# A change to a kernel

A Trainium2 kernel in raw Bass. Each change is traced through the code before it is run; then its result is given, and at the end why.

## The inputs

From the reference program:

~~~python
D_MODEL = 1024
BATCH = 1
SEQ = 256
DEPTH = 2
CHUNK = 64
HEAD_DIM = 64
N_Q_HEADS = 8
N_KV_HEADS = 2
ATTN_WIDTH = N_Q_HEADS * HEAD_DIM
KV_WIDTH = N_KV_HEADS * HEAD_DIM
WINDOW = 128
WINDOW_CHUNKS = WINDOW // CHUNK
ROPE_DIM = HEAD_DIM // 4
ROPE_THETA = 500000.0
CONV_WIDTH = D_MODEL // 2
CONV_KERNEL = 31
SSM_WIDTH = D_MODEL // 2
SSM_GROUP = 16
SSM_GROUPS = SSM_WIDTH // SSM_GROUP
SSM_STATE = 64
N_BRANCH = 3
D_FF = -(-8 * D_MODEL // (3 * 256)) * 256
EPS = 1e-6
DT_MIN = 1e-3
DT_MAX = 1e-1
NEG_INF = -1e30
OFF_K = ATTN_WIDTH
OFF_V = OFF_K + KV_WIDTH
OFF_CA = OFF_V + KV_WIDTH
OFF_CB = OFF_CA + CONV_WIDTH
OFF_SU = OFF_CB + CONV_WIDTH
OFF_G = OFF_SU + SSM_WIDTH
IN_WIDTH = OFF_G + N_BRANCH * D_MODEL
kernel_name = "hybrid_swa_conformer_s5_adaln_trunk"
~~~

The reference program's inputs, by name, type and shape:

~~~text
x: float32 [1, 256, 1024]
c: float32 [1, 1024]
positions: int32 [1, 256]
w_mod: float32 [2, 1024, 6144]
b_mod: float32 [2, 6144]
norm1_g: float32 [2, 1024]
w_in: float32 [2, 1024, 5376]
attn_sinks: float32 [2, 8]
w_attn_o: float32 [2, 512, 1024]
conv_dw_w: float32 [2, 31, 512]
conv_dw_b: float32 [2, 512]
conv_ln_g: float32 [2, 512]
conv_ln_b: float32 [2, 512]
conv_pw_w: float32 [2, 512, 1024]
ssm_a_re: float32 [2, 32, 64]
ssm_a_im: float32 [2, 32, 64]
ssm_log_dt: float32 [2, 32]
ssm_b_re: float32 [2, 32, 64, 16]
ssm_b_im: float32 [2, 32, 64, 16]
ssm_c_re: float32 [2, 32, 16, 64]
ssm_c_im: float32 [2, 32, 16, 64]
ssm_d: float32 [2, 512]
ssm_glu_a: float32 [2, 512, 1024]
ssm_glu_b: float32 [2, 512, 1024]
w_out: float32 [2, 1024, 1024]
norm2_g: float32 [2, 1024]
w_ffn_in: float32 [2, 1024, 5632]
w_ffn_out: float32 [2, 2816, 1024]
final_norm_g: float32 [1024]
~~~

## The kernel

This version passes the check below. Parts that the changes do not touch are left out, as marked.

~~~python
from contextlib import ExitStack
import numpy as np
import concourse.bass as bass
from concourse import mybir
ALU = mybir.AluOpType
ACT = mybir.ActivationFunctionType
F32 = mybir.dt.float32
F32R = mybir.dt.float32r
I32 = mybir.dt.int32
AX_X = mybir.AxisListType.X
P = 128
D = 1024
T = 256
DEPTH = 2
DK = D // P
# ... lines 16 to 25 left out
GROUP = 16
# ... lines 27 to 29 left out
FK = DFF // P
# ... lines 31 to 56 left out
NAMES = block_names()
NB = len(NAMES)
AT = {name: i for i, name in enumerate(NAMES)}
# ... lines 60 to 62 left out
    kind, n = name
    return TILES if kind in SINGLE or kind in PAIRED and n % 2 else 1
UNIT0 = [sum(n_units(NAMES[j]) for j in range(i)) for i in range(NB + 1)]
UNITS = UNIT0[NB]
NF = FK // 2
WIDE = range(AT[("glb", 0)], AT[("wo", 0)])
def plan_banks():
    bank_of, before, owner = {}, {}, {}
# ... lines 71 to 73 left out
        for i, (kind, n) in enumerate(NAMES):
# ... lines 75 to 96 left out
SCORES_AT = {19 + 3 * r: r for r in range(4)}
PROBS_AT = {t + PROBS_LAG: r for t, r in SCORES_AT.items()}
ATTEND_AT = {t + PROBS_LAG + 1: r for t, r in SCORES_AT.items()}
# ... lines 100 to 108 stand in the diff
BEFORE_NORM = (AT[("wo", 3)], NB - 1)
MIX_TURN_AT = {2 * AT[("cp", 1)] + 1: (0, 1), 2 * AT[("wo", 0)]: (2,), 2 * AT[("wo", 0)] + 1: (3,)}
PREP_AT = AT[("fg", 1)]
ACC_AT = {i: (1, ng, NORM_MODS + n) for ng, places in enumerate(((41, 42, 43, 44, 46, 47), (53, 56, 58, 59, 61, 62)))
          for n, i in enumerate(places)}
# ... lines 114 to 120 stand in the diff
C_SPREAD_AT = [{3: 0, 4: 1}, {PREP_AT + 15: 0, PREP_AT + 17: 1}]
TAPS_AT = [11, 2 * (PREP_AT + 19)]
DECAY_AT = [12, 2 * (PREP_AT + 20)]
# ... lines 124 to 148 left out
    for mi in range(1, DEPTH * NB):
# ... lines 150 to 152 left out
    count, slot_of, landed, after = [0] * N_RAW, {}, {}, {}
# ... lines 154 to 177 left out
class Steps:
    def __init__(self, sem):
        self.sem, self.n = sem, 0
    def __call__(self, ins):
        self.n += 1
        ins.then_inc(self.sem, 1)
        return self.n
def trunk(nc, A, out):
    with ExitStack() as ctx:
        def sb(name, shape, dt=F32):
            return ctx.enter_context(nc.sbuf_tensor(name, shape, dt))
        def sem(name):
            return ctx.enter_context(nc.semaphore(name))
        bank = [ctx.enter_context(nc.psum_tensor(f"bank{n}", [P, 512], F32)) for n in range(8)]
        b_mod, b_y = bank[2], bank[3]
        b_z = bank[4:8]
        b_out = bank[4:6]
        b_s, b_t = bank[6], bank[7]
        raw = [sb(f"raw{n}", [P, 2048]) for n in range(N_RAW)]
        whi = [sb(f"whi{n}", [P, 2048], F32R) for n in range(N_HI)]
# ... lines 198 to 205 stand in the diff
        blo = sb("blo", [P, 4, T], F32R)
        blx = sb("blx", [P, 2 * STEPS * CT * P])
# ... lines 208 to 226 left out
        tmp = sb("tmp", [P, 2, T])
# ... lines 228 to 234 left out
        ident = sb("ident", [P, P])
        ones = sb("ones", [P, P])
# ... lines 237 to 254 left out
        bn = yc[:, 0:2, :].rearrange("p a (s i) -> p a s i", i=GROUP)
# ... lines 256 to 280 left out
        s_b = [sem(f"b_landed{l}") for l in range(DEPTH)]
# ... lines 282 to 287 left out
        s_hi, s_unit, s_modused, s_modacc = sem("hi_ready"), sem("unit_ready"), sem("mod_weights_used"), sem("mod_accumulated")
        s_lo = {"pool": sem("lo_ready_pool"), "dve": sem("lo_ready_dve")}
        s_dve, s_act = sem("dve_step"), sem("act_step")
        s_out = sem("out_stored")
        ldt_spread, vec_tr, vec_cp, c_tr, silu_c, c_ready = (
            sem(n) for n in "ldt_spread vec_tr vec_cp c_tr silu_c c_ready".split())
        g_row, row_zero, s_bias, mod_row, mod_tr, mod_ready, scale_ready, g_ready = (
            sem(n) for n in "g_row row_zero bias_landed mod_row mod_tr mod_ready scale_ready g_ready".split())
        sq_ready, rb_ready, rms_ready, diag_ready, xt_ready, rinv_spread, rinv_copied, h_full, hhi_ready, hlo_ready = (
            sem(n) for n in "sq_ready rb_ready rms_ready diag_ready xt_ready rinv_spread rinv_copied h_full hhi_ready hlo_ready".split())
        mixed, mixt_ready, wo_read, fo_read, s_final_g = (
            sem(n) for n in "mixed mixt_ready wo_read fo_read final_g_landed".split())
        u_ready, z_ready, z_used, s_ready, y_ready, y_used, ys_hi, ys_lo = (
            sem(n) for n in "u_ready z_ready z_used s_ready y_ready y_used ys_hi ys_lo".split())
        qk_ready, rot_ready, rope_ready, vt_ready, v_ready = (
            sem(n) for n in "qk_ready rot_ready rope_ready vt_ready v_ready".split())
        sc_ready, mx_ready, ex_ready, den_ready, pr_ready, pt_ready, pt_copied, pv_ready, at_copied, at_hi, at_lo = (
            sem(n) for n in "sc_ready mx_ready ex_ready den_ready pr_ready pt_ready pt_copied pv_ready at_copied at_hi at_lo".split())
        sigb_ready, uc_ready, first_tap, conv_ready, csum_ready, mean_ready, cent_ready, csq_ready, cvar_ready, cstd_ready, cnorm_ready, csilu_ready, c_hi, c_lo = (
# ... lines 307 to 314 stand in the diff
            sem(n) for n in "pos_copied rope_ang rope_sin tab_ang tab_sin tab_ready".split())
        wo_half, fin_pool, fin_ready, scaled_pool, fin_act, fin_dve = (
            sem(n) for n in "wo_half fin_pool fin_ready scaled_pool fin_act fin_dve".split())
        w_in, w_ffn_in = A["w_in"], A["w_ffn_in"]
# ... lines 319 to 322 left out
        def turned_x(n, k):
            b = (1, 3, 4, 5) if n and n % 2 == 0 else (4, 5, 6, 7)
            return bank[b[k // 2]][:, (k % 2) * T:(k % 2 + 1) * T]
        def rinv_bank(n):
# ... lines 327 to 332 stand in the diff
        block = ctx.enter_context(nc.Block())
        def spread_gate(eng, l, ng):
            eng.wait_ge(s_ready, 2 * l + 2)
            eng.wait_ge(ys_lo, l + 1)
            eng.wait_ge(g_row, 16 * (2 * l + ng))
            eng.dma_start(g1 if ng == 1 else g2, gate_row[2 * l + ng - 1].rearrange("(o n) -> o n", o=1).to_broadcast([P, D])).then_inc(g_ready, 16)
        def store_gate(eng, l, ng):
            eng.wait_ge(mod_row, 3 * l + ng + 1)
            r = 64 * (ng - 1)
            eng.dma_start(gate_row[2 * l + ng - 1].rearrange("(q n) -> q n", q=2), modrow[r:r + 64:32, :]).then_inc(g_row, 16)
        def small_vectors(eng, l):
            for r0, n, name in ((R_N1, 8, "norm1_g"), (R_N2, 8, "norm2_g"), (R_DWB, 4, "conv_dw_b"),
                                (R_LNG, 4, "conv_ln_g"), (R_LNB, 4, "conv_ln_b"), (R_D, 4, "ssm_d")):
                eng.dma_start(rows[r0:r0 + n, :], A[name][l].rearrange("(r c) -> r c", c=P)).then_inc(s_rows[l], 16)
            for r0, name in ((R_ARE, "ssm_a_re"), (R_AIM, "ssm_a_im")):
                eng.dma_start(rows[r0:r0 + ST, :], A[name][l].rearrange("(s g) n -> s (g n)", g=2)).then_inc(s_rows[l], 16)
            eng.dma_start(ldt[:, :], A["ssm_log_dt"][l].rearrange("(s g) -> s g", g=2)).then_inc(s_rows[l], 16)
# ... lines 350 to 358 stand in the diff
        def load_x(eng):
            for j in range(2):
                eng.dma_start(x[:, j, :], A["x"][0, j * P:(j + 1) * P, :]).then_inc(s_x, 16)
        def load_bias(eng, l, ng):
            eng.dma_start(modrow[0:P:32, :],
                          A["b_mod"][l, ng * MODC:(ng + 1) * MODC].rearrange("(q n) -> q n", q=4)).then_inc(s_bias, 16)
        def late_constants(eng):
            eng.dma_start(rot[:, :], A["c_rot"]).then_inc(s_const2, 16)
            eng.dma_start(posi, A["positions"].to_broadcast([P, T])).then_inc(s_const2, 16)
            eng.dma_start(sink[:, :, :], A["attn_sinks"].rearrange("(o l) q -> o l q", o=1).to_broadcast([P, DEPTH, NQ])).then_inc(s_const2, 16)
        @block.sync
        def _(sp):
            sp.dma_start(crow[:, :], A["c"].rearrange("b (r c) -> (b r) c", c=P)).then_inc(s_c, 16)
            sp.dma_start(ident[:, :], A["c_ident"]).then_inc(s_const, 16)
            sp.dma_start(consts[:, :], A["c_small"]).then_inc(s_const, 16)
            def main(l, i, dst):
# ... lines 375 to 390 left out
                if kind in ("cp", "gla", "glb"):
                    w = A[{"cp": "conv_pw_w", "gla": "ssm_glu_a", "glb": "ssm_glu_b"}[kind]]
                    return [(k4, by_k(w, l)[:, :, n * 512:(n + 1) * 512])]
                if kind in ("fg", "fu"):
                    c0 = n * BC + (DFF if kind == "fu" else 0)
                    return [(k8, by_k(w_ffn_in, l)[:, :, c0:c0 + BC])]
                return [(dst.rearrange("p (k n) -> p k n", k=2), by_k(A["w_ffn_out"], l)[:, 2 * n:2 * n + 2, :])]
            for item in ITEMS:
                if item == ITEMS[1]:
# ... lines 400 to 406 stand in the diff
                was = AFTER.get(item)
                if was and was[0] == "main":
                    e = lo_engine(was[2])
                    sp.wait_ge(s_lo[e], LO_NO[(was[1], was[2])] + 1)
                elif was in ACC_NO:
                    sp.wait_ge(s_modacc, ACC_NO[was] + 1)
                elif was:
                    sp.wait_ge(s_modused, mod_no(was) + 1)
                dst, landed, _ = landed_in(item)
                if item[0] == "mod":
# ... lines 417 to 421 left out
                    if k == 6 and (l, ng) != (0, 0):
                        sp.wait_ge(mod_tr, 3 * l + ng)
                        load_bias(sp, l, ng)
                    sp.dma_start(dst, A["w_mod"][l, k * P:(k + 1) * P, ng * MODC:(ng + 1) * MODC]).then_inc(landed, 16)
                else:
                    if item[1:] == (0, AT[("gc", 3)]) and DEPTH > 1:
                        sp.wait_ge(gl_read, 4)
                        small_vectors(sp, 1)
                        load_taps(sp, 1)
                    for d, src in main(item[1], item[2], dst):
                        sp.dma_start(d, src).then_inc(landed, 16)
# ... lines 433 to 439 stand in the diff
                        spread_gate(sp, DEPTH - 1, 2)
                    if item[1:] == (DEPTH - 1, AT[("fg", 0)]):
                        sp.wait_ge(s_ready, 2 * DEPTH)
                        sp.dma_start(final_g, A["final_norm_g"].rearrange("(o n) -> o n", o=1).to_broadcast([P, D])).then_inc(s_final_g, 16)
            for j, c, done, value in ((0, 0, scaled_pool, 1), (0, 1, fin_act, 1), (1, 1, fin_dve, 1), (1, 0, fin_act, 2)):
                sp.wait_ge(done, value)
                sp.dma_start(out[0, j * P:(j + 1) * P, c * 512:(c + 1) * 512], gates[:, j, c * 512:(c + 1) * 512]).then_inc(s_out, 16)
            sp.wait_ge(s_out, 64)
        @block.tensor
        def _(pe):
            mm = nc.tensor.matmul
# ... lines 451 to 495 left out
            def keep_busy(o, n):
                for _ in range(n):
                    mm(o[:, 0:P], ident[:, :], ones[:, :], start=True, stop=True, skip_group_check=True)
# ... lines 499 to 513 left out
            def spread_rinv(n, t):
# ... lines 515 to 517 left out
                mm(rinv_bank(n)[:, t * P:(t + 1) * P], ones[:, :], rinv[:, t * P:(t + 1) * P], start=True, stop=True,
                   skip_group_check=True).then_inc(rinv_spread, 1)
# ... lines 520 to 625 left out
            def prep_round(l, n):
                b = n - 2
                if b < 0:
                    pe.wait_ge(c_twice, l + 1)
                else:
                    pe.wait_ge(bc_src, 2 * l + b // STEPS + 1)
                if l and n == 0:
                    pe.wait_ge(tap_cp, l + 1)
                elif l:
                    pe.wait_ge(bc_cp, ROUNDS * l + n)
                elif n >= 2:
                    pe.wait_ge(bc_cp, n - 1)
                elif n:
                    pe.wait_ge(mod_ready, 1)
                else:
                    pe.wait_ge(vec_cp, 1)
                for k in range(CT):
                    if b < 0:
                        src = csrc[:, n, k, :]
                    else:
                        t = b % STEPS
                        src = bsrc[b // STEPS][:, ST * t + 4 * k:ST * t + 4 * k + 4, :].rearrange("p s i -> p (s i)")
                    last = nc.tensor.transpose(round_bank(l, n)[:, k * P:(k + 1) * P], src, ident[:, :])
                last.then_inc(bc_tr, 1)
# ... lines 650 to 674 left out
            def main_block(l, i, middle):
                kind, n = NAMES[i]
                mi = l * NB + i
                W, V = whi[mi % N_HI], wlo[mi % N_LO]
                if mi:
# ... lines 680 to 682 left out
                w8 = [w[:, :].rearrange("p (k n) -> p k n", k=DK) for w in (W, V)]
                w4 = [w[:, :].rearrange("p (k n) -> p k n", k=4) for w in (W, V)]
                if n == 0 and kind in ("su", "fg"):
# ... lines 686 to 697 stand in the diff
                                mm(o[:, c * T:(c + 1) * T], w8[1][:, k, c * P:(c + 1) * P], hhi[:, k, :], start=False, stop=False, skip_group_check=True)
                    for k in range(DK):
                        pe.wait_ge(hlo_ready, h0 + k + 1)
                        for c in range(2):
                            last = mm(o[:, c * T:(c + 1) * T], w8[0][:, k, c * P:(c + 1) * P], hlo[:, k, :], start=False, stop=(k == DK - 1),
                                      skip_group_check=True)
                    last.then_inc(s_unit, 1)
                elif kind in SINGLE:
                    if n == 0 and kind != "gla":
                        pe.wait_ge({"ao": at_lo, "cp": c_lo, "glb": ys_lo}[kind], l + 1)
                    for t in range(TILES):
# ... lines 709 to 712 left out
                        last.then_inc(s_unit, 1)
# ... lines 714 to 737 left out
                elif kind == "fo":
                    pe.wait_ge(act_lo, l * NF + n + 1)
                    if n < NF - 2:
# ... lines 741 to 744 left out
                        last.then_inc(s_unit, 1)
                    elif n == NF - 2:
                        for tile in range(3):
                            ffn_out(mi, n, tile)
                            if tile == 1:
                                middle()
                    else:
                        ffn_out(mi, n, 0).then_inc(ffn_sum, 1)
                        ffn_out(mi, n, 1).then_inc(ffn_sum, 1)
                        middle()
# ... lines 755 to 760 stand in the diff
                        for k in range(DK):
                            st = [w[:, k, c * P:(c + 1) * P] for w in w8]
                            last = hi_lo(o[:, c * T:(c + 1) * T], st[0], st[1], hhi[:, k, :], hlo[:, k, :], k == 0, k == DK - 1)
                        if c == 0:
                            middle()
                    last.then_inc(s_unit, 1)
            def small_columns(l):
                pe.wait_ge(s_rows[l], 16 * N_ROWS)
                pe.wait_ge(ldt_spread, l + 1)
                if l:
                    pe.wait_ge(rinv_copied, 2 * l)
# ... lines 772 to 817 left out
            nc.tensor.transpose(b_mod[:, 0:DK], crow[:, :], ident[0:DK, 0:DK]).then_inc(c_tr, 1)
            for k in range(DK):
# ... lines 820 to 827 left out
                    for t in range(TILES):
                        spread_rinv(0, t)
# ... lines 830 to 836 stand in the diff
                if n == 0:
                    return
# ... lines 839 to 878 left out
        def _(pool):
# ... lines 880 to 890 left out
            for l in range(DEPTH):
                for i in range(NB):
                    if lo_engine(i) != "pool":
                        continue
                    mi = l * NB + i
# ... lines 896 to 909 left out
        def _(act):
            step = Steps(s_act)
            fn = nc.scalar.activation
            def halves(ap):
                return ap.rearrange("p (c t) -> p c t", c=2)
# ... lines 915 to 922 left out
            def unit(l, i, n=0):
                act.wait_ge(s_unit, l * UNITS + UNIT0[i] + n + 1)
                return bank[BANK_OF[(l, i, n)]][:, :]
# ... lines 926 to 949 left out
            def norm_hi(n, k0, k1):
                shift = M_SH2 if n % 2 else M_SH1
                for k in range(k0, k1):
                    act.wait_ge(h_full, DK * n + k + 1)
                    fn(hhi[:, k, :], h[:, k, :], ACT.Identity, bias=modv[:, shift + k:shift + k + 1]).then_inc(hhi_ready, 1)
            def rinv_copy(n):
                act.wait_ge(rinv_spread, TILES * (n + 1))
                fn(rinv_rows[:, :], rinv_bank(n)[:, 0:T], ACT.Copy).then_inc(rinv_copied, 1)
            def mix_hi(l, g):
# ... lines 959 to 967 stand in the diff
                fn(pw[:, 4], pw[:, 1], ACT.Sin, scale=PI_LOW).then_inc(prep_sin, 1)
            def round_copy(l, n):
                act.wait_ge(bc_tr, ROUNDS * l + n + 1)
                src = round_bank(l, n)[:, :]
                if n >= 2:
                    a, t = divmod(n - 2, STEPS)
                    fn(bl[:, a, t], src.rearrange("p (c n) -> p c n", c=CT), ACT.Copy).then_inc(bc_cp, 1)
                else:
                    if n == 0:
                        act.wait_ge(ct_zero, l + 1)
                    for g in range(2):
                        r = slice(HEAD * g, HEAD * (g + 1))
                        c = round_bank(l, n)[r, :].rearrange("p (s g o) -> p s g o", s=ST, g=2)[:, :, g, :]
                        fn(ct[r, n, :, GROUP * g:GROUP * (g + 1)], c, ACT.Copy, scale=(1.0, -1.0)[n])
                        last = fn(cc[r, n, :, :], c, ACT.Copy, scale=(1.0, -1.0)[n])
                    last.then_inc(bc_cp, 1)
# ... lines 984 to 1044 left out
            def att_hi(l):
                act.wait_ge(at_copied, 4 * (l + 1))
                act.wait_ge(s_unit, used(l * NB + AT[("gla", 1)]))
                fn(bhi[:, :, :], att, ACT.Copy).then_inc(at_hi, 1)
# ... lines 1049 to 1059 stand in the diff
                last.then_inc(csilu_ready, 1)
                act.wait_ge(csilu_ready, l + 1)
                act.wait_ge(s_unit, used(l * NB + AT[("ao", 1)]))
                fn(bhi[:, :, :], yc[:, :, :], ACT.Copy).then_inc(c_hi, 1)
# ... lines 1064 to 1067 left out
            def post(l, i):
# ... lines 1069 to 1073 left out
                elif kind == "q":
                    fn(qT[:, two, :], halves(unit(l, i)), ACT.Copy).then_inc(qk_ready, 1)
# ... lines 1076 to 1079 left out
                elif kind == "cb":
                    if 2 * l + n:
                        act.wait_ge(uc_ready, 2 * l + n)
                    fn(tmp[:, :, :], halves(unit(l, i)), ACT.Sigmoid).then_inc(sigb_ready, 1)
                elif kind in ("ga", "gc", "gs"):
# ... lines 1085 to 1087 left out
                    for t in range(TILES):
                        act.wait_ge(s_unit, l * UNITS + UNIT0[i] + t + 1)
# ... lines 1090 to 1094 left out
                        fn(gates[:, t, u * 512:(u + 1) * 512], bank[BANK_OF[(l, i - 1, t)]][:, :], ACT.Sigmoid).then_inc(gate_ready, 1)
                elif kind == "glb":
                    for t in range(TILES):
                        b = unit(l, i, t)
                        if n:
# ... lines 1100 to 1110 stand in the diff
                elif kind == "fu":
                    act.wait_ge(act_ready, l * NF + n + 1)
                    if n >= 2:
                        act.wait_ge(s_unit, used(l * NB + AT[("fo", n - 2)]))
                    a = 2 * (n % 2)
                    fn(bhi[:, a:a + 2, :], gate[:, a:a + 2, :], ACT.Copy).then_inc(act_hi, 1)
            def side(l, t):
                if t - 2 in SCORES_AT:
# ... lines 1119 to 1127 left out
                if t in SCORES_AT:
                    softmax_exp(l, SCORES_AT[t])
                if t == ATT_SPLIT_AT:
# ... lines 1131 to 1137 stand in the diff
                for g in MIX_TURN_AT.get(t, ()):
                    mix_hi(l, g)
                if l == 0 and t in ROUND_AT[0]:
                    for n in ROUND_AT[0][t]:
                        round_copy(0, n)
# ... lines 1143 to 1152 left out
            act.dma_start(iota[:, :], A["c_iota"]).then_inc(s_iota, 16)
            act.wait_ge(row_zero, 1)
            load_bias(act, 0, 0)
            act.wait_ge(c_tr, 1)
            fn(cact[:, :], b_mod[:, 0:DK], ACT.Silu).then_inc(silu_c, 1)
# ... lines 1158 to 1169 stand in the diff
                    if i in BEFORE_NORM:
                        fn(unused[:, :], consts[:, 7:8], ACT.Sqrt)
                    if i < NB - 1:
                        hi(l * NB + i + AHEAD)
                    else:
                        for p in range(4):
# ... lines 1176 to 1189 stand in the diff
                                b_spread(nl, B_SPREAD_AT[nl][i])
                            if i in C_SPREAD_AT[nl]:
                                c_spread(nl, C_SPREAD_AT[nl][i])
                    if NAMES[i] == ("wo", 3):
                        rinv_copy(2 * l + 1)
                        norm_hi(2 * l + 1, 0, DK)
# ... lines 1196 to 1204 left out
        def _(dve):
# ... lines 1206 to 1213 left out
            def halves(ap):
                return ap.rearrange("p (c t) -> p c t", c=2)
            def flat(ap):
                return ap[:, :, :].rearrange("p a b -> p (a b)")
            def lo(mi, half=None):
                if mi >= DEPTH * NB or lo_engine(mi % NB) != "dve":
                    return
                dve.wait_ge(s_hi, mi + 1)
                if mi >= N_LO:
                    dve.wait_ge(s_unit, used(mi - N_LO))
                n = slice(0, 2048) if half is None else slice(1024 * half, 1024 * half + 1024)
                part = V.tensor_tensor(wlo[mi % N_LO][:, n], raw[SLOT[("main", *divmod(mi, NB))]][:, n], whi[mi % N_HI][:, n].bitcast(F32),
                                       ALU.subtract)
                if half != 0:
                    part.then_inc(s_lo["dve"], 1)
            def unit(l, i, n=0):
                dve.wait_ge(s_unit, l * UNITS + UNIT0[i] + n + 1)
                return bank[BANK_OF[(l, i, n)]][:, :]
# ... lines 1232 to 1238 left out
            EARLY = ("ao", "cp", "gla", "wo")
# ... lines 1240 to 1246 left out
            def discretize(l):
                a_re, a_im = ssm_a(l)
                k = STEPS + 1
                dve.wait_ge(prep_exp, l + 1)
                step(tt(dr, dt, a_re, ALU.mult))
                then(tt(th, dt, a_im, ALU.mult))
                then(reduce_angle(ang, th, turn))
                then(V.tensor_scalar(turns, ang, 1.0 / TWO_PI, None, ALU.mult))
                steps = bcast(iota[:, NC:NC + k], ST)
                step(tt(pw[:, 0], steps, over_steps(dr).to_broadcast([P, k, ST]), ALU.mult))
                then(tt(pw[:, 1], steps, over_steps(turns).to_broadcast([P, k, ST]), ALU.mult))
                then(V.tensor_scalar(pw[:, 5], pw[:, 1], ROUND, ROUND, ALU.add, ALU.subtract))
                tt(pw[:, 1], pw[:, 1], pw[:, 5], ALU.subtract).then_inc(prep_ang, 1)
                then(tt(d1, a_re, a_re, ALU.mult))
                then(tt(d2, a_im, a_im, ALU.mult))
                then(tt(d1, d1, d2, ALU.add))
                then(V.reciprocal(d2, d1))
            def b_factor(l):
                a_re, a_im = ssm_a(l)
                dve.wait_ge(prep_sin, l + 1)
                then(tt(pw[:, 4], pw[:, 4], pw[:, 4], ALU.mult))
                then(V.tensor_scalar(pw[:, 4], pw[:, 4], -2.0, 1.0, ALU.mult, ALU.add))
                step(tt(p_re, pw[:, 2], pw[:, 4], ALU.mult))
                then(tt(p_im, pw[:, 2], pw[:, 3], ALU.mult))
                nim = p_im[:, 1, :]
                then(V.tensor_scalar(nre, p_re[:, 1, :], 1.0, None, ALU.subtract))
                step(tt(t1, nre, a_re, ALU.mult))
                then(tt(t2, nim, a_im, ALU.mult))
                then(tt(t1, t1, t2, ALU.add))
                then(tt(fre, t1, d2, ALU.mult))
                step(tt(t1, nim, a_re, ALU.mult))
                then(tt(t2, nre, a_im, ALU.mult))
                then(tt(t1, t1, t2, ALU.subtract))
                then(tt(fim, t1, d2, ALU.mult))
                f = [over_steps(x).to_broadcast([P, STEPS, ST]) for x in (fre, fim)]
                g_re, g_im, g = pw[:, 7, 0:STEPS], pw[:, 8, 0:STEPS], pw[:, 0, 0:STEPS]
                step(tt(g_re, p_re[:, 0:STEPS], f[0], ALU.mult))
                then(tt(g, p_im[:, 0:STEPS], f[1], ALU.mult))
                then(tt(g_re, g_re, g, ALU.subtract))
                step(tt(g_im, p_re[:, 0:STEPS], f[1], ALU.mult))
                then(tt(g, p_im[:, 0:STEPS], f[0], ALU.mult))
                then(tt(g_im, g_im, g, ALU.add))
# ... lines 1289 to 1367 left out
            def root(n, t):
                dve.wait_ge(rms_ready, TILES * n + t + 1)
                last = V.reciprocal(rt[:, t:t + 1], rt[:, t:t + 1])
                if n < 2 * DEPTH:
                    then(last)
                    last = V.tensor_scalar(rinv[:, t * P:(t + 1) * P], ident[:, :], rt[:, t:t + 1], None, ALU.mult)
                last.then_inc(diag_ready, 1)
# ... lines 1375 to 1414 left out
            def softmax_norm(l, r):
                dve.wait_ge(ex_ready, 4 * l + r + 1)
                then(V.tensor_tensor(den[:, :], den[:, :], esink[:, :], ALU.add))
                V.reciprocal(rden[:, :], den[:, :]).then_inc(den_ready, 1)
# ... lines 1419 to 1474 left out
                V.tensor_tensor(yc[:, :, :], yc[:, :, :], rows4(mean[:, :], 4), ALU.subtract).then_inc(cent_ready, 1)
            def conv_norm(l):
# ... lines 1477 to 1482 stand in the diff
                dve.wait_ge(ys_hi, l + 1)
# ... lines 1484 to 1491 stand in the diff
                    V.tensor_tensor(uc[:, 2 * n:2 * n + 2, PAD:PAD + T], halves(b), tmp[:, :, :], ALU.mult).then_inc(uc_ready, 1)
                    dve.wait_ge(uc_ready, 2 * l + n + 1)
                elif kind in ("ao", "cp", "gla"):
                    for t in parts:
                        cols = slice(n * 512, (n + 1) * 512)
                        v = 4 * l + 2 * n + t + 1
                        b = unit(l, i, t)
                        if t == 0 and n == 0:
                            dve.wait_ge(gate_ready, 12 * l + {"gla": 4, "ao": 8, "cp": 12}[kind])
                        if kind == "gla":
                            dve.wait_ge(glsig_ready, v)
                            tt(tmp[:, :, :], halves(b), prod[:, 2 * t:2 * t + 2, :], ALU.mult).then_inc(gl_read, 1)
                            dve.wait_ge(gl_read, v)
                            tt(mix[:, t, cols], flat(tmp), gates[:, t, cols], ALU.mult).then_inc(gl_mixed, 1)
                            dve.wait_ge(gl_mixed, v)
                        elif kind == "ao":
                            tt(flat(tmp), b, gates[:, t, cols], ALU.mult).then_inc(ao_read, 1)
# ... lines 1509 to 1515 left out
                elif kind == "wo":
# ... lines 1517 to 1519 left out
                    for p in [p for p in range(5) if PIECES[1][p][1] // 512 == u and PIECES[1][p][0] in parts]:
# ... lines 1521 to 1524 left out
                        else:
                            dve.wait_ge(s_unit, l * UNITS + UNIT0[i] + t + 1)
                        if p == 0:
                            dve.wait_ge(g_ready, 16 * (2 * l + 1))
                        b = b_y if p == 4 else bank[BANK_OF[(l, i - 1, t)]]
                        tt(flat(tmp)[:, 0:c1 - c0], b[:, 0:c1 - c0], g1[:, c0:c1], ALU.mult).then_inc(wo_read, 1)
                        dve.wait_ge(wo_read, v)
                        tt(x[:, t, c0:c1], x[:, t, c0:c1], flat(tmp)[:, 0:c1 - c0], ALU.add).then_inc(x_mid, 1)
                        dve.wait_ge(x_mid, v)
# ... lines 1534 to 1544 stand in the diff
                    dve.wait_ge(g_ready, 16 * (2 * l + 2))
                    for p, (t, c0, c1) in enumerate(PIECES[0]):
                        v = 4 * l + p + 1
                        if p < 3:
                            dve.wait_ge(ffn_sum, 3 * l + p + 1)
                        else:
                            dve.wait_ge(s_unit, used(l * NB + i))
                        tt(flat(tmp), bank[4 + p][:, :], g2[:, c0:c1], ALU.mult).then_inc(fo_read, 1)
                        dve.wait_ge(fo_read, v)
                        tt(x[:, t, c0:c1], x[:, t, c0:c1], flat(tmp), ALU.add).then_inc(x_next, 1)
# ... lines 1555 to 1565 stand in the diff
                            tt(gates[:, 1, c0:c0 + 512], x[:, 1, c0:c0 + 512], final_g[:, c0:c0 + 512], ALU.mult).then_inc(fin_ready, 1)
                        root(2 * l + 2, 1)
            def spread_ldt(l):
                dve.wait_ge(s_rows[l], 16 * N_ROWS)
                V.tensor_copy(ldtr.rearrange("s (g n) -> s g n", g=2), bcast(ldt[:, :], HEAD)).then_inc(ldt_spread, 1)
            def small_vectors_in(l):
# ... lines 1572 to 1575 left out
                V.tensor_copy(ldv[l][:, :], b_y[:, P:P + ST]).then_inc(vec_cp, 1)
            def taps_in(l):
                dve.wait_ge(tap_tr, l + 1)
                V.tensor_copy(tapv[l][:, :, :], b_y[:, 256:384].rearrange("p (c k) -> p c k", c=CT)[:, :, 0:TAPS]).then_inc(tap_cp, 1)
            def side(l, t):
                if l == 0 and t == TAP_COLUMNS_AT:
                    taps_in(0)
# ... lines 1583 to 1589 stand in the diff
                if t in SCORES_AT:
                    softmax_max(l, SCORES_AT[t])
                if t == SSM_Y_AT[l]:
# ... lines 1593 to 1612 left out
                    decay_table(l + 1)
                if t == UC_PAD_AT:
                    dve.wait_ge(bc_tr, ROUNDS * (l + 1))
# ... lines 1616 to 1623 stand in the diff
            spread_ldt(0)
            small_vectors_in(0)
            dve.wait_ge(s_const, 32)
            for t in range(TILES):
                root(0, t)
            dve.wait_ge(s_iota, 16)
            discretize(0)
# ... lines 1631 to 1637 left out
            for l in range(DEPTH):
                for i in range(NB):
# ... lines 1640 to 1644 left out
                    if NAMES[i][0] in EARLY:
                        post(l, i, (0,))
                    side(l, 2 * i + 1)
                    if (l, i) == (0, 2):
                        dve.wait_ge(s_const2, 16 * 3)
# ... lines 1650 to 1655 stand in the diff
                    if l + 1 < DEPTH:
# ... lines 1657 to 1676 stand in the diff
                        lo(l * NB + i + AHEAD, 0)
                        root(2 * l + 1, 1)
                        lo(l * NB + i + AHEAD, 1)
# ... lines 1680 to 1686 stand in the diff
_INS = ("x", "c", "positions", "w_mod", "b_mod", "norm1_g", "w_in", "attn_sinks", "w_attn_o", "conv_dw_w", "conv_dw_b",
        "conv_ln_g", "conv_ln_b", "conv_pw_w", "ssm_a_re", "ssm_a_im", "ssm_log_dt", "ssm_b_re", "ssm_b_im", "ssm_c_re",
# ... lines 1689 to 1709 left out
def kernel(**inputs):
# ... lines 1711 to 1714 left out
    A = {n: nc.dram_tensor(f"in_{n}", a.shape, mybir.dt.from_np(a.dtype), kind="ExternalInput").ap() for n, a in arrays.items()}
# ... lines 1716 to 1719 left out
~~~

## The check

Each version is built for the chip and then run in the instruction-level simulator with its race detector on. The run must end, and the outputs must be finite and agree with the reference within bounds. A version can fail by a data race, a semaphore race, a deadlock, NaN or inf, wrong values, a read of memory that it has not written, or a refusal by the build. The simulator fills memory that was never written with NaN and refuses most reads of bytes that still belong to an earlier tile.

## Change 1, to the kernel above

~~~diff
--- before.py
+++ after.py
@@ -100,9 +100,9 @@
 ATT_SPLIT_AT = 2 * AT[("ga", 0)] + 1
 TAP_COLUMNS_AT = 10
 UC_PAD_AT = 11
-CONV_PIECES = [(19, 20, 22, 23, 25, 27, 28, 30, 31, 33, 35, 36, 38, 39, 41, 43), (14, 15, 19, 20, 22, 24, 26, 28, 30, 31, 33, 35, 37, 39, 41, 43)]
+CONV_PIECES = [(19, 21, 22, 25, 27, 28, 31, 33, 34, 35, 37, 38, 39, 41, 43, 45), (14, 15, 19, 21, 22, 25, 27, 28, 31, 33, 35, 37, 39, 41, 43, 45)]
 CONV_AT = [{t: divmod(n, 8) for n, t in enumerate(ts)} for ts in CONV_PIECES]
-CONV_MEAN_AT, CONV_VAR_AT = 46, 48
+CONV_MEAN_AT, CONV_VAR_AT, CONV_LO_AT = 48, 50, 52
 NORM_MODS = 2
 MOD_AT = {0: {5 + 3 * (n // 2) + n % 2: (1, n) for n in range(DK)} | {19 + 3 * (n // 2) + n % 2: (2, n) for n in range(DK)}}
 MOD_AT[1] = {i: m for i, m in MOD_AT[0].items() if m[0] == 2}
@@ -114,7 +114,7 @@
 SUM_AT = {49: (1, 0), 64: (1, 1)}
 ROUNDS = 2 * STEPS + 2
 B_AT = [{}, {PREP_AT + 2: (0,), PREP_AT + 4: (1,)}]
-ROUND_AT = [{2: (0, 1), 5: (2, 3), 6: (4, 5), 7: (6, 7), 8: (8, 9)}, {2 * (PREP_AT + 5 + n) + 1: (n,) for n in range(ROUNDS)}]
+ROUND_AT = [{5: (2, 3), 6: (4, 5), 7: (6, 7), 8: (8, 9)}, {2 * (PREP_AT + 5 + n) + 1: (n,) for n in range(ROUNDS)}]
 TABLE_AT = [None, 2 * (PREP_AT + 10)]
 POWERS_AT = [[7, 9], [2 * (PREP_AT + 15), 2 * (PREP_AT + 17)]]
 B_SPREAD_AT = [{0: 0, 2: 1}, {PREP_AT + 3: 0, PREP_AT + 5: 1}]
@@ -198,8 +198,8 @@
         wlo = [sb(f"wlo{n}", [P, 2048], F32R) for n in range(N_LO)]
         x = sb("x", [P, TILES, D])
         h = sb("h", [P, DK, T])
-        hhi = sb("hhi", [P, DK, T], F32R)
-        hlo = sb("hlo", [P, DK, T], F32R)
+        hb = sb("hb", [P, DK, 2 * T], F32R)
+        hhi, hlo = hb[:, :, 0:T], hb[:, :, T:2 * T]
         gate = sb("gate", [P, DK, T])
         gates = gate[:, :, :].rearrange("p a b -> p (a b)").rearrange("p (t n) -> p t n", t=TILES)
         bhi = sb("bhi", [P, 4, T], F32R)
@@ -307,8 +307,8 @@
             sem(n) for n in "sigb_ready uc_ready first_tap conv_ready csum_ready mean_ready cent_ready csq_ready cvar_ready cstd_ready cnorm_ready csilu_ready c_hi c_lo".split())
         gate_ready, ao_read, cp_read, glsig_ready, gl_read, gl_mixed = (
             sem(n) for n in "gate_ready ao_read cp_read glsig_ready gl_read gl_mixed".split())
-        x_mid, x_next, silu_ready, act_ready, act_hi, act_lo, ffn_sum = (
-            sem(n) for n in "x_mid x_next silu_ready act_ready act_hi act_lo ffn_sum".split())
+        x_mid, x_next, silu_ready, act_ready, act_hi, act_lo, ffn_sum, ffn_half, ffn_read = (
+            sem(n) for n in "x_mid x_next silu_ready act_ready act_hi act_lo ffn_sum ffn_half ffn_read".split())
         prep_exp, prep_ang, prep_sin, bc_src, bc_tr, bc_cp, ca_ready, kt_ready, kf_zero, kf_ready = (
             sem(n) for n in "prep_exp prep_ang prep_sin bc_src bc_tr bc_cp ca_ready kt_ready kf_zero kf_ready".split())
         pos_copied, rope_ang, rope_sin, tab_ang, tab_sin, tab_ready = (
@@ -327,6 +327,13 @@
             return bank[1 if n == 0 else 3 if n % 2 else 6]
         def round_bank(l, n):
             return b_y if l else (b_y, b_mod)[n % 2]
+        def side_by_side(l, i):
+            return l == DEPTH - 1 and NAMES[i][0] in ("fg", "fu") and NAMES[i] != ("fg", 0)
+        def pair_banks(i):
+            return (bank[0], bank[1]) if NAMES[i][0] == "fg" else (b_mod, b_y)
+        def pair_no(i):
+            kind, n = NAMES[i]
+            return 2 * n - 1 + (kind == "fu")
         gate_row = nc.dram_tensor("gate_row", (2 * DEPTH, D), F32, kind="Internal").ap()
         def x_final(n, p):
             return (x_mid, 5 * (n // 2) + p + 1) if n % 2 else (x_next, 4 * (n // 2 - 1) + p + 1)
@@ -350,9 +357,8 @@
         def load_taps(eng, l):
             for r in ((slice(0, TAPS - 1), slice(TAPS - 1, TAPS)) if l == 0 else (slice(0, TAPS),)):
                 eng.dma_start(taps[l][r, :], A["conv_dw_w"][l][r, :]).then_inc(s_taps[l], 16)
-        def load_b(eng, l):
-            for c, name in enumerate(("ssm_b_re", "ssm_b_im")):
-                eng.dma_start(bn[:, c], A[name][l].rearrange("g n i -> (g n) i").rearrange("(s p) i -> p s i", p=P)).then_inc(s_b[l], 16)
+        def load_b(eng, l, c):
+            eng.dma_start(bn[:, c], A[("ssm_b_re", "ssm_b_im")[c]][l].rearrange("g n i -> (g n) i").rearrange("(s p) i -> p s i", p=P)).then_inc(s_b[l], 16)
         def load_c(eng, l):
             for c, name in enumerate(("ssm_c_re", "ssm_c_im")):
                 eng.dma_start(csrc[:, c, :, 0:HEAD], A[name][l].rearrange("g o n -> (g o) n").rearrange("(s p) n -> p s n", p=P)).then_inc(s_cc[l], 16)
@@ -400,7 +406,7 @@
                     load_x(sp)
                 if item == ("main", 0, 2):
                     load_c(sp, 0)
-                    load_b(sp, 0)
+                    load_b(sp, 0, 0)
                 if item == ("main", 0, 3):
                     late_constants(sp)
                     load_taps(sp, 0)
@@ -433,7 +439,8 @@
                     if item[1] == 0 and DEPTH > 1 and item[2] == AT[("fg", 0)]:
                         sp.wait_ge(c_lo, 1)
                         load_c(sp, 1)
-                        load_b(sp, 1)
+                        load_b(sp, 1, 0)
+                        load_b(sp, 1, 1)
                     if item[1:] == (DEPTH - 1, AT[("fo", 0)]):
                         store_gate(sp, DEPTH - 1, 2)
                     if item[1:] == (DEPTH - 1, AT[("fo", 1)]):
@@ -686,12 +693,16 @@
                     o = unit_bank(l, i)
                     h0 = H_PER_LAYER * l + H0[kind]
                     for k in range(DK):
+                        if mi == 0 and k:
+                            mm(bank[1][:, 0:64], ident[:, :], ones[:, 0:64], start=True, stop=True, skip_group_check=True)
                         pe.wait_ge(hhi_ready, h0 + k + 1)
                         for c in range(2):
                             for w in (w8 if mi else w8[:1]):
                                 mm(o[:, c * T:(c + 1) * T], w[:, k, c * P:(c + 1) * P], hhi[:, k, :], start=(k == 0 and c == 0 and w is w8[0]), stop=False,
                                    skip_group_check=True)
                     if mi == 0:
+                        for r in range(2):
+                            prep_round(0, r)
                         pe.wait_ge(s_lo[lo_engine(0)], LO_NO[(0, 0)] + 1)
                         for k in range(DK):
                             for c in range(2):
@@ -755,6 +766,24 @@
                         ffn_out(mi - 1, n - 1, 3).then_inc(s_unit, 1)
                         ffn_out(mi, n, 2).then_inc(ffn_sum, 1)
                         ffn_out(mi, n, 3).then_inc(s_unit, 1)
+                elif side_by_side(l, i):
+                    o, j = pair_banks(i), pair_no(i)
+                    for c in range(2):
+                        if j == 0 and c == 0:
+                            pe.wait_ge(mod_ready, 3 * DEPTH)
+                            pe.wait_ge(rinv_copied, 2 * DEPTH)
+                        elif j == 1 and c == 0:
+                            pe.wait_ge(silu_ready, NF * l + 1)
+                        elif j > 1:
+                            pe.wait_ge(ffn_read, 2 * (j - 2) + c + 1)
+                        for k in range(DK):
+                            mm(o[c][:, :], w8[0][:, k, c * P:(c + 1) * P], hb[:, k, :], start=(k == 0), stop=False, skip_group_check=True)
+                            last = mm(o[c][:, 0:T], w8[1][:, k, c * P:(c + 1) * P], hhi[:, k, :], start=False, stop=(k == DK - 1),
+                                      skip_group_check=True)
+                        if c == 0:
+                            last.then_inc(ffn_half, 1)
+                            middle()
+                    last.then_inc(s_unit, 1)
                 else:
                     o = unit_bank(l, i)
                     for c in range(2):
@@ -830,7 +859,7 @@
                 if k in (5, 6, 7):
                     keep_busy(bank[0], 4)
             mod_columns(0)
-            keep_busy(bank[0], 10)
+            keep_busy(bank[0], 17)
             def behind_norm(l, i):
                 n = 2 * l + (NAMES[i][0] == "fg")
                 mods = mods_at(l, i)
@@ -959,9 +988,10 @@
                 n, t = divmod(g, TILES)
                 act.wait_ge(mixt_ready, 4 * l + g + 1)
                 fn(hhi[:, 4 * n:4 * n + 4, t * P:(t + 1) * P], (b_s, b_t)[g % 2][:, :].rearrange("p (k q) -> p k q", k=4), ACT.Copy).then_inc(hhi_ready, 1)
-            def prep(l):
+            def prep_dt(l):
                 act.wait_ge(vec_cp, l + 1)
                 fn(small[:, 0, :], ldv[l][:, :], ACT.Exp).then_inc(prep_exp, 1)
+            def prep_steps(l):
                 act.wait_ge(prep_ang, l + 1)
                 fn(pw[:, 2], pw[:, 0], ACT.Exp)
                 fn(pw[:, 3], pw[:, 1], ACT.Sin, scale=2 * PI_LOW)
@@ -1049,11 +1079,13 @@
             def conv_mean(l):
                 act.wait_ge(csum_ready, l + 1)
                 fn(mean[:, :], b_t[:, 0:T], ACT.Copy, scale=1.0 / CW).then_inc(mean_ready, 1)
+            def conv_square(l):
                 act.wait_ge(cent_ready, l + 1)
                 fn(uc[:, :, 0:T], yc[:, :, :], ACT.Square).then_inc(csq_ready, 1)
-            def conv_silu(l):
+            def conv_std(l):
                 act.wait_ge(cvar_ready, l + 1)
                 fn(mean[:, :], b_t[:, T:2 * T], ACT.Sqrt, bias=consts[:, 7:8], scale=1.0 / CW).then_inc(cstd_ready, 1)
+            def conv_silu(l):
                 act.wait_ge(cnorm_ready, l + 1)
                 for c in range(CT):
                     last = fn(yc[:, c, :], yc[:, c, :], ACT.Silu, scale=vec[l][:, R_LNG + c:R_LNG + c + 1], bias=vec[l][:, R_LNB + c:R_LNB + c + 1])
@@ -1100,11 +1132,15 @@
                             act.wait_ge(gl_read, 4 * l + t + 1)
                         fn(prod[:, 2 * t:2 * t + 2, :], halves(b), ACT.Sigmoid).then_inc(glsig_ready, 1)
                 elif kind == "fg":
-                    b = unit(l, i)
-                    if n >= 2:
-                        act.wait_ge(act_lo, l * NF + n - 1)
                     a = 2 * (n % 2)
-                    fn(gate[:, a:a + 2, :], halves(b), ACT.Silu).then_inc(silu_ready, 1)
+                    if side_by_side(l, i):
+                        act.wait_ge(ffn_read, 2 * pair_no(i) + 2)
+                        b = gate[:, a:a + 2, :]
+                    else:
+                        b = halves(unit(l, i))
+                        if n >= 2:
+                            act.wait_ge(act_lo, l * NF + n - 1)
+                    fn(gate[:, a:a + 2, :], b, ACT.Silu).then_inc(silu_ready, 1)
                 elif kind == "wo":
                     for p in {1: (0, 1), 3: (2, 3, 4)}.get(n, ()):
                         mean_square(2 * l + 1, p)
@@ -1131,7 +1167,11 @@
                     att_hi(l)
                 if t == CONV_MEAN_AT:
                     conv_mean(l)
+                if t == CONV_MEAN_AT + 1:
+                    conv_square(l)
                 if t == CONV_VAR_AT:
+                    conv_std(l)
+                if t == CONV_VAR_AT + 1:
                     conv_silu(l)
                 if t == SSM_HI_AT[l]:
                     ssm_hi(l)
@@ -1158,12 +1198,16 @@
             act.wait_ge(s_const, 32)
             for p in range(4):
                 mean_square(0, p)
-            prep(0)
+            prep_dt(0)
+            prep_steps(0)
             table(0)
             rinv_copy(0)
+            load_b(act, 0, 1)
             hi(0)
             norm_hi(0, 0, DK)
             hi(1)
+            for n in range(2):
+                round_copy(0, n)
             for l in range(DEPTH):
                 for i in range(NB):
                     side(l, 2 * i)
@@ -1176,14 +1220,15 @@
                             mean_square(2 * l + 2, p)
                         hi(l * NB + i + AHEAD)
                     side(l, 2 * i + 1)
-                    if l + 1 < DEPTH:
-                        if i == PREP_AT:
-                            prep(l + 1)
-                    if (l, i) == (0, 2):
+                    if l + 1 < DEPTH and i == PREP_AT:
+                        prep_dt(l + 1)
+                    if (l, i) == (0, 3):
                         act.wait_ge(rope_ang, 1)
                         fn(sinr[:, :], tmp[:, 0, :], ACT.Sin)
                         fn(cosr[:, :], tmp[:, 0, :], ACT.Sin, scale=0.5).then_inc(rope_sin, 1)
                     post(l, i)
+                    if l + 1 < DEPTH and i == PREP_AT + 1:
+                        prep_steps(l + 1)
                     if l == 0:
                         for nl in range(DEPTH):
                             if i in B_SPREAD_AT[nl]:
@@ -1477,6 +1522,7 @@
                 dve.wait_ge(cstd_ready, l + 1)
                 then(V.reciprocal(mean[:, :], mean[:, :]))
                 V.tensor_tensor(yc[:, :, :], yc[:, :, :], rows4(mean[:, :], 4), ALU.mult).then_inc(cnorm_ready, 1)
+            def conv_lo(l):
                 dve.wait_ge(c_hi, l + 1)
                 V.tensor_tensor(blo[:, :, :], yc[:, :, :], bhi[:, :, :].bitcast(F32), ALU.subtract).then_inc(c_lo, 1)
             def ssm_lo(l):
@@ -1484,8 +1530,19 @@
                 in_time = "p k (n j) -> p k n j"
                 tt(blo[:, :, :].rearrange(in_time, j=STEPS), ys[:, :, :].rearrange("p k (j n) -> p k n j", j=STEPS),
                    bhi[:, :, :].bitcast(F32).rearrange(in_time, j=STEPS), ALU.subtract).then_inc(ys_lo, 1)
+            def add_sides(l, i, c):
+                kind, n = NAMES[i]
+                if c == 0:
+                    dve.wait_ge(ffn_half, pair_no(i) + 1)
+                else:
+                    dve.wait_ge(s_unit, l * UNITS + UNIT0[i] + 1)
+                b = pair_banks(i)[c]
+                o = tmp[:, c, :] if kind == "fu" else gate[:, 2 * (n % 2) + c, :]
+                V.tensor_reduce(o, b[:, :].rearrange("p (s t) -> p t s", s=2), AX_X, ALU.add).then_inc(ffn_read, 1)
             def post(l, i, parts=(0, 1)):
                 kind, n = NAMES[i]
+                if side_by_side(l, i):
+                    add_sides(l, i, 1)
                 if kind == "ca":
                     b = unit(l, i)
                     dve.wait_ge(sigb_ready, 2 * l + n + 1)
@@ -1534,11 +1591,15 @@
                         if p == 3:
                             root(2 * l + 1, 0)
                 elif kind == "fu":
-                    b = unit(l, i)
                     a = slice(2 * (n % 2), 2 * (n % 2) + 2)
                     v = l * NF + n + 1
+                    if side_by_side(l, i):
+                        dve.wait_ge(ffn_read, 2 * pair_no(i) + 2)
+                        b = tmp[:, :, :]
+                    else:
+                        b = halves(unit(l, i))
                     dve.wait_ge(silu_ready, v)
-                    V.tensor_tensor(gate[:, a, :], halves(b), gate[:, a, :], ALU.mult).then_inc(act_ready, 1)
+                    V.tensor_tensor(gate[:, a, :], b, gate[:, a, :], ALU.mult).then_inc(act_ready, 1)
                     dve.wait_ge(act_hi, v)
                     V.tensor_tensor(blo[:, a, :], gate[:, a, :], bhi[:, a, :].bitcast(F32), ALU.subtract).then_inc(act_lo, 1)
                 elif kind == "fo" and n == NF - 1:
@@ -1555,11 +1616,12 @@
                         dve.wait_ge(x_next, v)
                         if p == 1 and l + 1 < DEPTH:
                             lo((l + 1) * NB, 0)
-                    root(2 * l + 2, 0)
+                        if p == 2 and l + 1 == DEPTH:
+                            root(2 * l + 2, 0)
                     if l + 1 < DEPTH:
+                        root(2 * l + 2, 0)
                         lo((l + 1) * NB, 1)
                         root(2 * l + 2, 1)
-                        lo((l + 1) * NB + 1, 0)
                     else:
                         dve.wait_ge(s_final_g, 16)
                         for c0 in (0, 512):
@@ -1583,7 +1645,7 @@
                 if t == ROPE_AT:
                     for c in range(3):
                         rope(l, c)
-                if t - 1 in SCORES_AT:
+                if t - 1 in SCORES_AT and t % 2:
                     softmax_norm(l, SCORES_AT[t - 1])
                 if t == ATT_SPLIT_AT:
                     att_lo(l)
@@ -1616,8 +1678,12 @@
                     then(V.memset(uc[:, :, 0:PAD], 0.0))
                 if t in CONV_AT[l]:
                     conv(l, *CONV_AT[l][t])
+                if t in SCORES_AT and t % 2:
+                    softmax_norm(l, SCORES_AT[t])
                 if t == CONV_VAR_AT:
                     conv_norm(l)
+                if t == CONV_LO_AT:
+                    conv_lo(l)
             V.memset(modrow[:, :], 0.0).then_inc(row_zero, 1)
             dve.wait_ge(silu_c, 1)
             V.tensor_copy(cact32[:, :, :], bcast(cact[:, :], 32)).then_inc(c_ready, 1)
@@ -1650,6 +1716,7 @@
                         then(V.tensor_copy(tmp[:, 1, :], posi))
                         then(V.tensor_scalar(tmp[:, 1, :], tmp[:, 1, :], consts[:, 6:7], None, ALU.mult))
                         reduce_angle(tmp[:, 0, :], tmp[:, 1, :], kT[:, :]).then_inc(rope_ang, 1)
+                    if (l, i) == (0, 3):
                         dve.wait_ge(rope_sin, 1)
                         then(V.tensor_tensor(cosr[:, :], cosr[:, :], cosr[:, :], ALU.mult))
                         then(V.tensor_scalar(cosr[:, :], cosr[:, :], -2.0, 1.0, ALU.mult, ALU.add))
@@ -1657,20 +1724,22 @@
                         if i == PREP_AT - 1:
                             small_vectors_in(l + 1)
                             taps_in(l + 1)
-                        if i == PREP_AT:
-                            discretize(l + 1)
-                        if i == PREP_AT + 1:
-                            b_factor(l + 1)
                     if l + 1 < DEPTH and NAMES[i] == ("wo", 2):
                         spread_ldt(l + 1)
+                    if side_by_side(l, i):
+                        add_sides(l, i, 0)
                     if i < NB - 1 and NAMES[i] != ("wo", 3):
                         if i != NB - 2:
                             lo(l * NB + i + AHEAD)
                     if (l, i) == (0, 0):
                         b_source(0, 1)
+                    post(l, i, (1,) if NAMES[i][0] in EARLY else (0, 1))
                     if l + 1 < DEPTH and i in B_AT[l + 1]:
                         b_source(l + 1, B_AT[l + 1][i][0])
-                    post(l, i, (1,) if NAMES[i][0] in EARLY else (0, 1))
+                    if l + 1 < DEPTH and i == PREP_AT:
+                        discretize(l + 1)
+                    if l + 1 < DEPTH and i == PREP_AT + 1:
+                        b_factor(l + 1)
                     for m3 in acc_at(l, i):
                         mod_accumulate(*m3)
                     if NAMES[i] == ("wo", 3):
@@ -1680,7 +1749,7 @@
                         norm(l, "fg", 2 * l + 1, scale2, M_SH2)
                 if l + 1 < DEPTH:
                     norm(l + 1, "su", 2 * l + 2, scale1, M_SH1)
-                    lo((l + 1) * NB + 1, 1)
+                    lo((l + 1) * NB + 1)
             dve.wait_ge(diag_ready, TILES * (2 * DEPTH + 1))
             dve.wait_ge(fin_ready, 2)
             V.tensor_scalar(gates[:, 1, 512:1024], gates[:, 1, 512:1024], rt[:, 1:2], None, ALU.mult).then_inc(fin_dve, 1)
~~~

### Trace

1. Hunks in order.
- Schedule: `CONV_PIECES`, `CONV_MEAN_AT` 48, `CONV_VAR_AT` 50, new `CONV_LO_AT` 52. `ROUND_AT[0]` loses `2: (0, 1)`.
- Buffers: `hhi`, `hlo` become halves of `hb` [P,8,512]. Semaphores `ffn_half` and `ffn_read` are added.
- Helpers `side_by_side`, `pair_banks`, `pair_no`. `load_b` takes one component.
- SP: component 0 for layer 0, both for layer 1.
- PE: filler matmuls into `bank[1]`, rounds 0 and 1 inside block 0, and a new FFN branch on banks 0/1 and 2/3.
- ACT: `prep` and the conv steps are split, `fg` works in place on `gate`, `load_b(act, 0, 1)` is added, early `round_copy`, sines at i = 3.
- DVE: `conv_lo`, `add_sides`, the `fu` operand from `tmp`, `root`/`lo` moves, `softmax_norm` slots, `discretize`, `b_factor` and `b_source` after `post`.

2. Arithmetic of the new branch. `mm(o[c][:, :], w8[0]..., hb[:, k, :], start=(k == 0)` puts whi*hhi in columns 0:256 and whi*hlo in 256:512. The second matmul adds wlo*hhi to columns 0:256. The sum of the two sides is the old three-term product. The output is 512 fp32, exactly one 2 KiB bank. The Trainium skill (PSUM) says `first_mm` clears the bits of the whole bank on the quadrants written; the first matmul of each c covers its whole bank, and each c has its own bank. No group loses bits.

3. Space and type. `hb` takes 8*512*4 = 16384 bytes, the same as the two old tensors. The slices remain [P,8,256] views, and `hhi[:, k, :]` still indexes them.

4. Bank reuse in the branch. `fu0` is j = 0, `fg1` 1, `fu1` 2, and the last, `fu10`, is 20. `ffn_read` reaches 2j+1 after c = 0 and 2j+2 after c = 1. PE at j = 2, c = 0 waits for 1, and c = 1 for 2: exactly the reads of pair 0 in banks 2 and 3. At j = 20, c = 1 the wait is 38, pair 18's second read. Does j = 1 overwrite `fg0`'s unit? `pe.wait_ge(silu_ready, NF * l + 1)` closes that. For j = 0, `mod_ready` 6 and `rinv_copied` 4 cover the modulation columns and the norm's row in bank 3. DVE reads bank c only after `ffn_half` j+1 or that block's `s_unit`, so PE is by then on another bank.

5. `tmp` and `gate` hazards. `fu` n writes both `tmp` halves, then waits `ffn_read` 2j+2 before multiplying, so the same-engine read after write is semaphored. The next write of `tmp` follows the `act_hi` wait, which follows the completed multiply (`act_ready`). ACT's `fg` dropped its `act_lo` wait. Does a stale reader of `gate` remain? DVE itself now writes `gate[:, 2 * (n % 2) + c]`, after it waited `act_hi` for n-2, which covers ACT's copy; its own `blo` subtraction for n-2 is covered by the `act_hi` wait of `fu` n-1, which follows `act_ready` on a multiply issued after that subtraction. ACT writes only after `ffn_read` 2j+2. Ordered.

6. Is there a cycle in that stretch? ACT at `fg` waits for `add_sides` c = 1; DVE gets there after `lo(i + AHEAD)`, which needs ACT's `hi(i + AHEAD)`, issued before ACT's `post(i)`. DVE at `fu` waits `silu_ready`, from ACT's previous block. No loop.

7. The reduction: `b[:, :].rearrange("p (s t) -> p t s", s=2)` is [P,256,2] read from PSUM, output [P,256] fp32 in SBUF. One PSUM input to VectorE is legal, and the stepped read is only slower.

8. Filler into bank 1 during block 0. Bank 1 held `rinv_bank(0)`. The filler runs only for k >= 1, after `hhi_ready` 1, which ACT raises after `rinv_copy(0)`. So the read is over. It would spoil su0 if su0's unit lay in bank 1; the bank plan's lines are left out. The bank-0 keep-busy matmuls show no such conflict either way.

9. Early rounds. PE issues `prep_round(0, 0)` and `(0, 1)` after all eight `hhi_ready` waits; ACT has by then issued `norm_hi`, then `hi(1)`, then waits `bc_tr`. Round 0 waits `c_twice` and `vec_cp`, round 1 `mod_ready`. `load_c` is issued by SP ahead of item main 2's own slot wait. Who raises `c_twice` and `ct_zero` is left out; nothing printed puts them behind unit 0. Round 2 still waits `bc_cp` 1, round 3 waits 2, and the count order is unchanged.

10. `load_b` split: 16 from SP and 16 from ACT reach `s_b[0]`, total 32. A wait for the full 32 is sound for two queues; a wait for 16 would not be. The wait is in left-out lines, but the complex B product needs both parts. ACT reaches the load after `prep_steps(0)`, `table(0)` and `rinv_copy(0)`, which depend on DVE's `discretize(0)`, `table(0)` and `root`, all issued by DVE before `b_source(0, 0)`. No cycle.

11. Rope split. DVE writes the angle to `tmp[:, 0, :]` at i = 2, and ACT reads it at i = 3. Does anything write `tmp` in between? A `cb` post would. Layer 1's conv starts at t = 14 with only two pieces before 19, and the `uc` pad is at t = 11, so ca0 is near i = 6, cb0 near 5, leaving i = 2 and 3 to q. ACT's q post writes `qT`. DVE's side steps 6 and 7 include the powers at 7, whose scratch is left out. `kT` is only angle scratch and is finished at `rope_ang`.

12. Conv. Both tuples hold 16 entries, last at 45, before 48. ACT: mean 48, square 49, std 50, silu 51. DVE: norm 50, lo 52. DVE at 50 waits `cstd_ready` from ACT at 50, and `conv_lo` at 52 waits `c_hi` from ACT at 51. By the block widths, cp comes near i = 27, after t = 52; `MIX_TURN_AT`, first user of `b_t` after it, starts inside cp1. `bhi` is still guarded by `used(... ("ao", 1))`.

13. Softmax: scores at 19, 22, 25, 28 give norms at 19, 23, 25, 29: four, in order. The norm at 19 waits ACT's exp at 19, whose `mx_ready` comes earlier in the same DVE side step. `rden` is rewritten at 23 only after `ex_ready` for r = 1, which ACT raises after its step 21 read.

14. Prep for layer 1: `prep_dt` at 35, `discretize` after `post(35)`, `prep_steps` after ACT's `post(36)`, `b_factor` after DVE's `post(36)`, `b_source` at 37. ACT's `post(36)` needs only DVE's `post(36)`, which precedes `b_factor`. No cycle.

15. Tail. `root(4, 0)` after p = 2 needs only tile 0's squares, whose pieces precede. `lo(67)` whole, after the norm, raises `s_lo` once, as the halves did.

16. Weighing: no printed line breaks an order or a value. The riskiest new access is the DVE/PE reuse of banks 0 to 3, closed by `pe.wait_ge(ffn_read, 2 * (j - 2) + c + 1)`. What remains is unseen scratch aliasing, around the angle in `tmp` first and then the `s_b` wait, either of which would show as a race. The forecast is a pass.

Verdict before the run: it passes the check (chance of passing: 77 in 100).

### Result

The version passed the check. It also gave the right result on a Trainium2 chip.

## Why change 1 passed

A near version deadlocked:

~~~text
DeadlockException: Deadlock detected!
simulate(): machine quiescent with 9 timeline(s) still parked — deadlock:
  Core 0: DVE is stuck at I-9981 (TensorReduce, kernel.py:1523): ffn_half (Sem214) is 0 and must be >= 1. Nothing found on this core adds to it.
  Core 0: SP is stuck at I-434 (DMACopy, kernel.py:438): lo_ready_dve (Sem130) is 102 and must be >= 103. DVE I-9984 (TensorTensor, kernel.py:1252) would add 1, but comes 2 instructions after I-9981, where DVE is stuck; 29 more instructions would add to it.
[cut]
~~~

From that version to this one:

~~~diff
--- before.py
+++ after.py
@@ -767,4 +767,22 @@
                         ffn_out(mi, n, 2).then_inc(ffn_sum, 1)
                         ffn_out(mi, n, 3).then_inc(s_unit, 1)
+                elif side_by_side(l, i):
+                    o, j = pair_banks(i), pair_no(i)
+                    for c in range(2):
+                        if j == 0 and c == 0:
+                            pe.wait_ge(mod_ready, 3 * DEPTH)
+                            pe.wait_ge(rinv_copied, 2 * DEPTH)
+                        elif j == 1 and c == 0:
+                            pe.wait_ge(silu_ready, NF * l + 1)
+                        elif j > 1:
+                            pe.wait_ge(ffn_read, 2 * (j - 2) + c + 1)
+                        for k in range(DK):
+                            mm(o[c][:, :], w8[0][:, k, c * P:(c + 1) * P], hb[:, k, :], start=(k == 0), stop=False, skip_group_check=True)
+                            last = mm(o[c][:, 0:T], w8[1][:, k, c * P:(c + 1) * P], hhi[:, k, :], start=False, stop=(k == DK - 1),
+                                      skip_group_check=True)
+                        if c == 0:
+                            last.then_inc(ffn_half, 1)
+                            middle()
+                    last.then_inc(s_unit, 1)
                 else:
                     o = unit_bank(l, i)
~~~

DVE now sums each FFN pair in two reads. For c = 0, `add_sides` waits `ffn_half` at `pair_no(i) + 1`; the only increment is PE's `last.then_inc(ffn_half, 1)` in the `side_by_side` branch.

The near version lacks that branch, so `fu` 0 falls to the old `else`, which raises only `s_unit`. DVE then parks at the first TensorReduce with `ffn_half` 0 against 1, as the message says ("Nothing found on this core adds to it"). `add_sides(l, i, 0)` stands before `lo(l * NB + i + AHEAD)`, so `lo_ready_dve` stays at 102 and SP waits for 103.

With the branch, PE raises `ffn_half` after c = 0 of each pair, and this needs no DVE work issued later than that read. Bank reuse holds by `pe.wait_ge(ffn_read, 2 * (j - 2) + c + 1)`: pair j writes bank c only after DVE read pair j-2 from it. The last pair, j = 20, waits for 37 and 38, exactly the two reads of pair 18. `pe.wait_ge(silu_ready, NF * l + 1)` covers `fg` 0's unit before pair 1.

The deciding rule, that a wait needs a reachable increment, comes from the code and the message. The Trainium skill adds that `first_mm` clears a whole bank's bits; here each c has its own bank.

The trace in hindsight. The forecast was right. Step 4 decided it, with step 6 on progress. Step 14's 35, 36 and 37 agree with the printed sizes. The input width 5376 gives 21 blocks, each the size of 256 columns, the four half-width weights give 8 and `wo` 4, so `("fg", 0)` is block 33. `PREP_AT` is `("fg", 1)`, which `pair_no` puts after `("fu", 0)`, so it is block 35 if those blocks stand next to each other; the full block order is left out. The step's argument about cycles does not depend on the number.

Step 6 passed over DVE's c = 0 wait on `ffn_half` ahead of `lo`, which is the wait the near version died on.

Steps 8 to 12 and 15 leaned on left-out lines: the bank plan, the raisers of `c_twice` and `ct_zero`, the `s_b` wait, block order and `PIECES`. The pass shows no reported fault there in the simulator; the chip run separately gave the right result.

To carry over. When a consumer is moved to a new half-way semaphore, find the producer branch that raises it for every block the consumer's condition selects, and check what the consumer's engine issues behind that wait. For reused PSUM banks, recount the read semaphore at the first, second and last pair.
